# A change to a kernel

A Trainium2 kernel in Tile. Each change is traced through the code before it is run; then its result is given, and at the end why.

## The inputs

From the reference program:

~~~python
D_MODEL = 1024
BATCH = 1
SEQ = 512
DEPTH = 1
CTX_LEN = 256
GRID_W = 64
MIX_W = 2 * D_MODEL
SSD_HEADDIM = 64
SSD_W = 3 * MIX_W // 4
SSD_HEADS = SSD_W // SSD_HEADDIM
SSD_GROUPS = 4
SSD_HPG = SSD_HEADS // SSD_GROUPS
SSD_STATE = 128
SSD_CONV = 5
SSD_CHUNK = 128
CONV_CH = SSD_W + 2 * SSD_GROUPS * SSD_STATE
XBCDT_COLS = CONV_CH + 2 * SSD_HEADS
POOL_W = MIX_W - SSD_W
POOL_WINDOWS = (2, 4, 8, 16)
POOL_GROUPS = len(POOL_WINDOWS)
POOL_GW = POOL_W // POOL_GROUPS
IN_COLS = XBCDT_COLS + SSD_W + POOL_W
N_EXPERTS = 32
TOP_K = 4
D_FF = D_MODEL
SWIGLU_ALPHA = 1.702
SWIGLU_LIMIT = 7.0
MOE_BLOCK = 128
RMS_EPS = 1e-6
kernel_name = "hybrid_ssd_pool_moe_prefix_dit"
_drawn_inputs = setup_inputs
def setup_inputs(seed: int = 0) -> dict:
    key = jax.random.key(seed)
    ks = jax.random.split(key, 25)
    f32 = jnp.float32
    def nrm(k, shape, s):
        return jax.random.normal(k, shape, f32) * s
    dt0 = jnp.exp(jax.random.uniform(ks[10], (DEPTH, 2, SSD_HEADS), f32,
                                     math.log(1e-3), math.log(1e-1)))
    return {
        "x": nrm(ks[0], (BATCH, SEQ, D_MODEL), 1.0),
        "c": nrm(ks[1], (BATCH, D_MODEL), 1.0),
        "ctx": nrm(ks[2], (BATCH, CTX_LEN, D_MODEL), 1.0),
        "c_ctx": nrm(ks[3], (D_MODEL,), 1.0),
        "w_mod": nrm(ks[4], (DEPTH, D_MODEL, 6 * D_MODEL), 0.5 * D_MODEL ** -0.5),
        "b_mod": nrm(ks[5], (DEPTH, 6 * D_MODEL), 0.01),
        "norm1_w": 1.0 + nrm(ks[6], (DEPTH, D_MODEL), 0.02),
        "norm2_w": 1.0 + nrm(ks[7], (DEPTH, D_MODEL), 0.02),
        "w_in": nrm(ks[8], (DEPTH, D_MODEL, IN_COLS), D_MODEL ** -0.5),
        "conv_w": nrm(ks[9], (DEPTH, SSD_CONV, CONV_CH), SSD_CONV ** -0.5),
        "conv_b": nrm(ks[11], (DEPTH, CONV_CH), 0.01),
        "dt_bias": dt0 + jnp.log(-jnp.expm1(-dt0)),
        "a_log": jnp.log(jax.random.uniform(ks[12], (DEPTH, 2, SSD_HEADS), f32, 1.0, 16.0)),
        "d_skip": 1.0 + nrm(ks[13], (DEPTH, SSD_HEADS), 0.1),
        "ssd_norm_w": 1.0 + nrm(ks[14], (DEPTH, SSD_W), 0.02),
        "pool_w": nrm(ks[15], (DEPTH, POOL_GROUPS, POOL_GW, POOL_GW), POOL_GW ** -0.5),
        "pool_scale": 1.0 + nrm(ks[16], (DEPTH, POOL_W), 0.1),
        "w_out": nrm(ks[17], (DEPTH, MIX_W, D_MODEL), MIX_W ** -0.5),
        "router_w": nrm(ks[18], (DEPTH, D_MODEL, N_EXPERTS), D_MODEL ** -0.5),
        "router_b": nrm(ks[19], (DEPTH, N_EXPERTS), 0.01),
        "w1": nrm(ks[20], (DEPTH, N_EXPERTS, D_MODEL, 2 * D_FF), D_MODEL ** -0.5),
        "b1": nrm(ks[21], (DEPTH, N_EXPERTS, 2 * D_FF), 0.01),
        "w2": nrm(ks[22], (DEPTH, N_EXPERTS, D_FF, D_MODEL), D_FF ** -0.5),
        "b2": nrm(ks[23], (DEPTH, N_EXPERTS, D_MODEL), 0.01),
        "final_norm_w": 1.0 + nrm(ks[24], (D_MODEL,), 0.02),
    }
def setup_inputs(seed=0):
    import zlib
    import numpy as np
    out = dict(_drawn_inputs(seed))
    spreads = {}
    factors = {'ctx': 5.267,
     'c_ctx': 4.696,
     'b_mod': 2.959,
     'norm1_w': 4.801,
     'norm2_w': 10.602,
     'conv_b': 22.606,
     'd_skip': 200.0,
     'ssd_norm_w': 17.826,
     'pool_scale': 3.118,
     'router_b': 22.143,
     'b1': 25.575,
     'b2': 64.0,
     'final_norm_w': 22.306}
    for name, (base, spread) in spreads.items():
        noise = np.random.default_rng([zlib.crc32(name.encode()), seed]).standard_normal(out[name].shape)
        drawn = base * np.exp(spread * noise) if base else spread * noise
        out[name] = jnp.asarray(drawn.astype(out[name].dtype))
    for name, factor in factors.items():
        out[name] = (out[name] * factor).astype(out[name].dtype)
    return out
~~~

## The kernel

This version passes the check below. Parts that the changes do not touch are left out, as marked.

~~~python
import numpy as np
import concourse.bass as bass
from concourse import mybir
F32 = mybir.dt.float32
F32R = mybir.dt.float32r
BF16 = mybir.dt.bfloat16
I32 = mybir.dt.int32
U32 = mybir.dt.uint32
AF = mybir.ActivationFunctionType
ALU = mybir.AluOpType
AX = mybir.AxisListType
PSUM = bass.MemoryType.PSUM
DRAM = bass.MemoryType.DRAM
P = 128
D = 1024
KT = D // P
T = 512
# ... lines 18 to 24 left out
GW = HPG * HD
SSD_W = H * HD
COL_B = SSD_W
COL_C = COL_B + G * P
COL_DT = COL_C + G * P
COL_Z = COL_DT + 2 * H
COL_U = COL_Z + SSD_W
E = 32
FF = 1024
EPS = 1e-6
# ... lines 35 to 44 stand in the diff
    parts = {
        "ident": k == l,
        "up": k <= l,
        "ones": np.ones((P, P)),
    }
    cols = np.zeros((P, 16), np.float32)
    cols[:, 0] = np.arange(P)
    cols[:, 1] = T + np.arange(P)
    cols[:, 2] = -(T + np.arange(P))
    cols[:, 3] = np.arange(P) % E
    cols[:, 4] = np.arange(P) + 1
    parts["cols"] = cols
    parts["eid"] = np.broadcast_to(np.arange(E)[None, :], (P, E))
# ... lines 58 to 67 left out
    parts["iota1"] = np.broadcast_to(np.arange(1, P + 1)[None, :], (P, P))
    parts["rankp"] = np.broadcast_to(np.array(RANK)[None, :], (P, E))
    rows = np.zeros((P, 2, P), np.float32)
    rows[:E, 0, :] = np.arange(E)[:, None]
    rows[:E, 1, :] = np.array([sum(c) for c in CAPS])[:, None]
    parts["erow"] = rows[:, 0]
    parts["crow"] = rows[:, 1]
    at = 0
    arrs = []
    CONST["cuts"] = ("lowr", "pool2", "iota1")
    for n, a in parts.items():
        a = np.asarray(a, np.float32)
        CONST[n] = (at, at + a.shape[1])
        at += a.shape[1]
        arrs.append(a)
    return np.ascontiguousarray(np.concatenate(arrs, axis=1))
def mixer_and_moe(tc, a):
    nc = tc.nc
    SC, VE, PO, PE, SP = nc.scalar, nc.vector, nc.gpsimd, nc.tensor, nc.sync
    def c_(name):
        lo, hi = CONST[name]
        i = sum(lo >= c for c in CUTS[1:])
        return cons[i][:, lo - CUTS[i]:hi - CUTS[i]]
    CUTS = [0] + [CONST[n][0] for n in CONST["cuts"]] + [a["consts"].shape[1]]
# ... lines 92 to 106 left out
    def raw_tile(shape):
        return strm.tile(shape, F32, name="raw", tag="raw", bufs=RAW)
    cs_scr = dram.tile([2, NT, 32, P], F32, name="cs_scr")
    mod_scr = dram.tile([4, D], F32, name="mod_scr")
    h2_scr = dram.tile([T, D], F32, name="h2_scr")
    acc_scr = dram.tile([T, D], F32, name="acc_scr")
# ... lines 113 to 116 left out
    def as_rows(src):
        return src.rearrange("o (r p) -> (o r) p", p=P) if len(src.shape) == 2 else \
            src.rearrange("(r p) -> r p", p=P)
    ident = c_("ident")
    SP.dma_start(rows0[0:8, :], as_rows(a["c"]))
    SC.dma_start(ident, a["consts"][:, 0:P])
# ... lines 123 to 127 left out
    at = 0
    for src, n in ((a["norm1_w"], 8), (a["b_mod"][:, 0:2 * D], 16), (a["conv_b"], 20),
                   (a["ssd_norm_w"], 12), (a["pool_scale"], 4)):
        small.append((rows1[at:at + n, :], as_rows(src)))
# ... lines 132 to 138 left out
    TAGS = (("y", 2), ("y", 2), ("act", 1), ("ah", 1), ("xh", 1), ("al", 1), ("xl", 1), ("g2", 1))
    phx = tc.alloc_tile_pool(name="phx", bufs=1, side="right", reuse_waits="tile")
    hx = [phx.tile([P, 2, T], F32R, name=f"hx{i}", tag=t, bufs=n) for i, (t, n) in enumerate(TAGS)]
# ... lines 142 to 144 left out
    def row_of(t, k):
        return t[k // 2][:, k % 2, :] if isinstance(t, list) else t[:, k, :]
# ... lines 147 to 151 left out
    hch = phc.tile([P, KT, TC], F32R, name="hch")
    hcl = phc.tile([P, KT, TC], F32R, name="hcl")
    pst = tc.alloc_tile_pool(name="pst", bufs=1, side="left", reuse_waits="tile")
    xt = pst.tile([P, NT + NTC, D], F32, name="xt")
# ... lines 156 to 158 left out
    PE.transpose(tp0[:, 0:16], rows0, ident[0:16, 0:16])
# ... lines 160 to 163 left out
    sil = cst.tile([P, KT, 2], F32, name="sil")
    VE.tensor_scalar(sil.rearrange("p k two -> p two k"), s2.rearrange("p (two k) -> p two k", two=2),
                     0.5, None, op0=ALU.mult)
    sil4 = cst.tile([P, KT, 4], F32R, name="sil4")
    VE.tensor_copy(sil4[:, :, 0:2], sil)
    VE.tensor_tensor(sil4[:, :, 2:4], sil, sil4[:, :, 0:2].bitcast(F32), op=ALU.subtract)
# ... lines 170 to 172 left out
    def small_vectors():
        tp1 = bank("S")
        PE.transpose(tp1[:, 0:60], rows1, ident[0:60, 0:60])
        VE.tensor_copy(pv1, tp1[:, 0:60])
        tp2 = bank("S")
        PE.transpose(tp2[:, 0:100], rows2, ident[0:100, 0:100])
# ... lines 179 to 183 left out
    def split_weights(r, shape):
        hi = strm.tile(shape, F32R, name="hi", tag="hi", bufs=HLB)
        lo = strm.tile(shape, F32R, name="lo", tag="lo", bufs=HLB)
        SC.activation(hi, r, AF.Copy)
        flip[0] += 1
        e = PO if POOL_EVERY[0] and flip[0] % POOL_EVERY[0] == 0 else VE
        e.tensor_tensor(lo, r, hi.bitcast(F32), op=ALU.subtract)
# ... lines 191 to 193 left out
    for k in range(KT):
        for h in range(2):
            r = raw_tile([P, D])
            wdma = SP.dma_start(r, wm[:, k, h * D:(h + 1) * D])
            hi, lo = split_weights(r, [P, D])
            for i, w in enumerate((hi, lo)):
                for j in range(2):
                    last = PE.matmul(modp[2 * h + j][0:4, :], lhsT=sil4[:, k, :], rhs=w[:, j * T:(j + 1) * T],
                                     start=(k == 0 and i == 0), stop=(k == KT - 1 and i == 1))
# ... lines 203 to 210 left out
    def load_pair(cols, kk):
        if ahead and ahead[0][0] == (cols, kk):
            return ahead.pop(0)[1:]
        r = raw_tile([P, 2, T])
        at = 0
        for col, w in cols:
# ... lines 217 to 227 left out
    then = [[(con[:, P:], con_src[:, P:])], [scan_con], [pool_con, (pw, a["pool_w"].rearrange("o g i f -> i (o g) f"))]]
    with tc.issue_after(last.ins):
# ... lines 230 to 232 left out
    mrow = pst.tile([4, 2 * D], F32, name="mrow")
    for j in range(4):
        if j % 2:
            SC.activation(mrow[:, j * T:(j + 1) * T], modp[j][0:4, :], AF.Copy)
# ... lines 237 to 239 left out
    for j in range(16):
        PE.transpose(mtp[:, 4 * j:4 * j + 4], mrow[:, j * P:(j + 1) * P], ident[0:4, 0:4])
    modv = cst.tile([P, 16, 2], F32, name="modv")
    mparts = mtp[:, 0:64].rearrange("p (j t) -> p j t", t=4)
    VE.tensor_tensor(modv, mparts[:, :, 2:4], pv1[:, 8:24].unsqueeze(2).broadcast_to([P, 16, 2]), op=ALU.add)
    VE.tensor_tensor(modv, modv, mparts[:, :, 0:2], op=ALU.add)
    sc = cst.tile([P, KT, 2], F32, name="sc")
    VE.scalar_tensor_tensor(sc, modv[:, 8:16, :], 1.0,
                            pv1[:, 0:8].unsqueeze(2).broadcast_to([P, KT, 2]),
# ... lines 249 to 259 left out
    for lo, n, which, oh_, ol_ in ((NT, NTC, 1, hch, hcl), (0, NT, 0, hxh, hxl)):
        for k in range(KT):
            tp = bank("S")
# ... lines 263 to 272 left out
    pa = tc.alloc_tile_pool(name="pctx", bufs=1, side="left", reuse_waits="tile")
# ... lines 274 to 278 left out
        hi, lo = load_cols(col)
# ... lines 280 to 285 left out
    def token_major(cols, xh_, xl_, bks):
        for kk in range(KT // 2):
# ... lines 288 to 293 left out
            for i in range(2):
                k = 2 * kk + i
                for c, bk in enumerate(bks):
                    sl = slice(c * P, (c + 1) * P)
# ... lines 298 to 307 left out
    def z_block(j, pool, name):
        js = slice(j * T, (j + 1) * T)
        for c, bk in enumerate(token_major(((COL_Z + j * T, T),), hxh, hxl, [bank("A") for _ in range(NT)])):
# ... lines 311 to 314 left out
        SC.activation(ac, src, AF.Identity, scale=cw[:, 2, ct:ct + 1], bias=cb[:, ct:ct + 1])
# ... lines 316 to 321 left out
        at = pg.tile([P, 2, T], F32, name="at", bufs=3)
# ... lines 323 to 327 left out
        VE.scalar_tensor_tensor(out, tt, 1.0, ac, op0=ALU.add, op1=ALU.mult)
    def to_tokens(src, dst, n):
        tp = bank("S")
# ... lines 331 to 345 left out
    def mod_row(q):
# ... lines 347 to 361 left out
        br = pa.tile([P, D], F32, name="mraw", bufs=3)[0:1, :]
# ... lines 363 to 372 left out
    def ctx_conv(g, ctxp):
        xc = pa.tile([P, NTC, T], F32, name="xc", bufs=2)
        for j2 in range(2):
            tp = bank("S")
# ... lines 377 to 396 left out
            tp = bank("S")
# ... lines 398 to 436 left out
    VE.tensor_tensor(t1, t1, t0, op=ALU.min)
    SC.activation(t1, t1, AF.Exp)
    VE.tensor_scalar(t2, t1, 1.0, None, op0=ALU.add)
# ... lines 440 to 442 left out
    VE.tensor_tensor(t3, t3, t2, op=ALU.mult)
    VE.tensor_tensor(t1, t1, t3, op=ALU.subtract)
    VE.scalar_tensor_tensor(dt, t0, 0.0, t1, op0=ALU.max, op1=ALU.add)
# ... lines 446 to 451 left out
    F, B = slice(0, H), slice(H, 2 * H)
# ... lines 453 to 460 left out
    VE.tensor_tensor(wdec, wdec, dt, op=ALU.mult)
# ... lines 462 to 474 left out
    VE.tensor_tensor(nb, nb, cpv, op=ALU.subtract)
# ... lines 476 to 478 left out
    PE.matmul(cpv, lhsT=c_("ones"), rhs=la[:, 0:NT, :], start=True, stop=True, skip_group_check=True)
# ... lines 480 to 493 left out
    pa = tc.alloc_tile_pool(name="pa", bufs=1, side="left", reuse_waits="tile")
    ssq = cst.tile([P, NT, G], F32, name="ssq")
    grp = {}
    def start_group(g):
        grp[g] = dict(bt=pg.tile([P, T], F32, name="bt", bufs=2),
                      btok=pa.tile([P, NT, P], F32, name="btok", bufs=2),
                      xh=pa.tile([P, NT, GW], F32, name="xh", bufs=2),
# ... lines 501 to 529 left out
    def scan(g, c):
# ... lines 531 to 533 left out
        bt, ctile, xh, sb, sf = q["bt"], q["ctile"], q["xh"], q["sb"], q["sf"]
# ... lines 535 to 539 left out
            row = pa.tile([P, HPG, P], F32, name="row", bufs=ROWB)
# ... lines 541 to 553 left out
        VE.tensor_tensor(m, m, rows[1], op=ALU.add)
# ... lines 555 to 574 left out
        VE.tensor_tensor(ysl, ysl, yc, op=ALU.mult)
        SC.activation(yc, ysl, AF.Square, accum_out=ssq[:, c, g:g + 1])
# ... lines 577 to 582 left out
            ts[3] = pg.tile([P, 4, 2 * P], F32R, name=f"cat{n}03", tag="at", bufs=3)
        with tc.issue_after(newest[0].ins):
            ubk = token_major(((COL_U, T),), hxh, hxl, [bank("A") for _ in range(NT)])
        for c, bk in enumerate(ubk):
# ... lines 587 to 612 left out
    sums = {}
    def out_proj(pr, kks, n=1):
# ... lines 615 to 638 left out
        def wmul(kk, c):
            hi, lo = ws[kk]
            sl = slice(c % 2 * P, (c % 2 + 1) * P)
# ... lines 642 to 699 left out
    for c in range(NT):
# ... lines 701 to 704 left out
        if c % 2 == 0:
            SC.activation(yt[c], yt[c], AF.Copy, scale=rst[:, c:c + 1])
        else:
            VE.tensor_scalar(yt[c], yt[c], rst[:, c:c + 1], None, op0=ALU.mult)
    for pr in range(2):
        cath, catl = cat[pr]
        for k2 in range(6):
            tp = bank("S")
            for i in range(2):
                kk = 2 * k2 + i
                for c in range(2):
                    PE.transpose(tp[:, (2 * i + c) * P:(2 * i + c + 1) * P],
                                 yt[2 * pr + c][:, kk * P:(kk + 1) * P], ident)
            for i in range(2):
                kk = 2 * k2 + i
                w = ssdw[:, kk:kk + 1]
                src = tp[:, i * 2 * P:(i + 1) * 2 * P]
                SC.activation(cath[kk // 4][:, kk % 4, :], src, AF.Copy, scale=w)
                VE.scalar_tensor_tensor(catl[kk // 4][:, kk % 4, :], src, w, cath[kk // 4][:, kk % 4, :].bitcast(F32),
                                        op0=ALU.mult, op1=ALU.subtract)
# ... lines 725 to 729 left out
    late_rows = [phx.tile([P, D], F32, name=n, tag=t, bufs=b) for n, (t, b) in
                 zip(("x10", "x11", "x12", "x13", "g1", "sh2", "sc2", "g2"), TAGS)]
    x1, (g1, sh2, sc2, g2) = late_rows[0:4], late_rows[4:8]
    pc = tc.alloc_tile_pool(name="pc", bufs=1, side="right", reuse_waits="tile")
    lcon = con_tile(pc)
    gate = pc.tile([P, NT, E], F32, name="gate")
# ... lines 736 to 745 left out
    rw = pd.tile([P, KT, E], F32, name="rw")
# ... lines 747 to 755 left out
    PE.transpose(mc[:, 0:16], mrow2, ident[0:16, 0:16])
# ... lines 757 to 759 left out
    for k in range(KT):
        PE.matmul(rbp[0:1, 0:E], lhsT=mcol[:, k:k + 1], rhs=rw[:, k, :], start=(k == 0), stop=(k == KT - 1))
# ... lines 762 to 767 left out
    VE.tensor_tensor(rw, rw, mcol[:, 8:16].unsqueeze(2).broadcast_to([P, KT, E]), op=ALU.mult)
    acc_w = []
    def normed(c):
        h2 = pd.tile([P, D], F32, name="h2", bufs=2)
# ... lines 772 to 780 left out
    def route(c):
        junk = pd.tile([P, D], F32, name="h2", bufs=2)
        SC.activation(junk, x1[c], AF.Square, accum_out=s2s[:, c:c + 1])
        VE.tensor_scalar(s2s[:, c:c + 1], s2s[:, c:c + 1], 1.0 / D, EPS, op0=ALU.mult, op1=ALU.add)
        PO.tensor_tensor(r2s[:, c:c + 1], s2s[:, c:c + 1], halfneg[:, 0:1], op=ALU.pow)
        h2t = pd.tile([P, KT, P], F32, name="h2t", bufs=1)
        for hh in range(2):
            tp = bank("S")
            for k in range(4):
                PE.transpose(tp[:, k * P:(k + 1) * P], x1[c][:, (hh * 4 + k) * P:(hh * 4 + k + 1) * P], ident)
            o = h2t[:, hh * 4:(hh + 1) * 4, :].rearrange("p k t -> p (k t)")
            if hh or c >= H2T:
                SC.activation(o, tp, AF.Copy)
            else:
                VE.tensor_copy(o, tp)
        lg = bank("S")
        for k in range(KT):
            PE.matmul(lg[:, 0:E], lhsT=h2t[:, k, :], rhs=rw[:, k, :], start=(k == 0), stop=(k == KT - 1))
# ... lines 799 to 812 left out
        VE.tensor_tensor(oh, c_("eid").unsqueeze(1).broadcast_to([P, 4, E]),
                         idf.unsqueeze(2).broadcast_to([P, 4, E]), op=ALU.is_equal)
        VE.tensor_reduce(mask[:, c, :], oh.rearrange("p k e -> p e k"), axis=AX.X, op=ALU.add)
        tops[c] = ex, sm, oh
    def gates(c):
# ... lines 818 to 820 left out
        VE.tensor_tensor(oh, oh, ex.unsqueeze(2).broadcast_to([P, 4, E]), op=ALU.mult)
        VE.tensor_reduce(gate[:, c, :], oh.rearrange("p k e -> p e k"), axis=AX.X, op=ALU.add)
    rkm = pc.tile([P, NT, E], F32, name="rkm")
# ... lines 824 to 828 left out
    for c in range(NT):
        VE.tensor_copy(rc_[:, c, 0:1], c_("cols")[:, 0:1])
        VE.memset(rc_[:, c, 1:2], float(c * P))
    VE.memset(rc_[:, :, 2:3], 1.0)
    cols = c_("cols")
    def slot_tokens(ts, n, pool, pre):
        ix = pool.tile([P, n], F32, name=pre + "ix")
        VE.tensor_tensor(ix, ts[:, :, 0], ts[:, :, 1], op=ALU.add)
        VE.scalar_tensor_tensor(ix, ts[:, :, 2], cols[:, 2:3], ix, op0=ALU.mult, op1=ALU.add)
        VE.tensor_scalar(ix, ix, cols[:, 1:2], None, op0=ALU.add)
# ... lines 839 to 847 left out
    def table(c):
# ... lines 849 to 858 left out
        VE.tensor_tensor(hot2, c_("iota1").unsqueeze(1).broadcast_to([P, 2, P]),
                         rkm[:, c, 0:2].unsqueeze(2).broadcast_to([P, 2, P]), op=ALU.is_equal)
        for e in range(2):
            PE.matmul(tab[:, FT + 3 * e:FT + 3 * e + 3], lhsT=hot2[:, e, :], rhs=rc_[:, c, :],
                      start=(c == 0 and e == 0), stop=(c == NT - 1), skip_group_check=True)
# ... lines 864 to 867 left out
        ts = pc.tile([P, 2, 3], F32, name="fts")
        VE.tensor_copy(ts, tab[:, FT:FT + 6].rearrange("p (e s) -> p e s", s=3))
        ix = slot_tokens(ts, 2, pc, "f")
        ixa = pc.tile([P, 2], I32, name="ixa")
        last = VE.tensor_copy(ixa, ix)
        first.append((ixa, last))
        for i in acc_w[2:]:
            tc.add_manual_dep(i.ins, last.ins.name, mybir.DependencyInfo(
                mybir.DependencyClass.Sync, mybir.DependencyReason.DATA), reason="the first rows go ahead")
        lead_in(ixa)
        with tc.issue_after(last.ins):
            slots(c - 1)
            slots(c)
    def slots(c):
# ... lines 882 to 884 left out
        VE.tensor_copy(R[:, :, 0:3], rc_[:, c, :].unsqueeze(1).broadcast_to([P, E, 3]))
        VE.tensor_copy(R[:, :, 3], gate[:, c, :])
        VE.tensor_tensor(gd, gate[:, c, :], R[:, :, 3], op=ALU.subtract)
        VE.tensor_copy(R[:, :, 4], gd)
        VE.tensor_tensor(gd, gd, R[:, :, 4], op=ALU.subtract)
        VE.tensor_copy(R[:, :, 5], gd)
        EB = 8
        for eb in range(E // EB):
            hot = pd.tile([P, EB, P], BF16, name="hot", bufs=2)
            VE.tensor_tensor(hot, c_("iota1").unsqueeze(1).broadcast_to([P, EB, P]),
                             rkm[:, c, eb * EB:(eb + 1) * EB].unsqueeze(2).broadcast_to([P, EB, P]),
                             op=ALU.is_equal)
            for i in range(EB):
                e = eb * EB + i
# ... lines 899 to 915 stand in the diff
    W = 2 * FF
    turn = [0, 0]
    loads = [0]
    own = [(strm, SR)]
    ring = [(pcat, RC)] * 3 + [(strm, SR)] * SR + [(pcat, RC)] * (RC - 3)
    hring = [(strm, "hi", "lo", SH)] * SH + [(pcat, "hl", "hl", 2)]
    def after(i, j, how, why):
# ... lines 923 to 927 left out
    def ring_load(src):
# ... lines 929 to 932 left out
        i = SP.dma_start(r if len(src.shape) == 2 else r.rearrange("p (k n) -> p k n", k=2), src)
# ... lines 934 to 938 left out
    def ring_split(r):
        pool, th, tl, n = hring[turn[1] % len(hring)]
        hi = pool.tile([P, W], F32R, name="hi", tag=th, bufs=n)
        lo = pool.tile([P, W], F32R, name="lo", tag=tl, bufs=n)
        turn[1] += 1
        ia = SC.activation(hi, r, AF.Copy)
        i = VE.tensor_tensor(lo, r, hi.bitcast(F32), op=ALU.subtract)
# ... lines 946 to 955 left out
    def w1_pair(e, kk, h):
        return pair(of_expert(a["w1"][0], e)[:, h * FF:(h + 1) * FF], kk)
    def w2_pair(e, kk):
        return pair(of_expert(a["w2"][0], e), kk)
    def gather(t, col, m):
        PO.indirect_dma_start(out=t[0:m, :], out_offset=None, in_=h2_scr,
                              in_offset=bass.IndirectOffsetOnAxis(ap=col[0:m, :], axis=0),
# ... lines 963 to 968 stand in the diff
            tp = tbank()
            for k in range(4):
                PE.transpose(tp[:, k * P:k * P + m], src[0:m, (h * 4 + k) * P:(h * 4 + k + 1) * P],
                             ident[0:m, 0:m])
            o = hi[:, h * 4:(h + 1) * 4, 0:m]
            v = tp.rearrange("p (k t) -> p k t", k=4)[:, :, 0:m]
            SC.activation(o, v, AF.Copy)
            VE.tensor_tensor(lo[:, h * 4:(h + 1) * 4, 0:m], v, o.bitcast(F32), op=ALU.subtract)
        return hi, lo
    xgs = [pc.tile([P, D], F32, name=f"xg{i}") for i in range(2)]
# ... lines 979 to 981 left out
    def lead_in(ixa):
        for p in range(2):
            gather(xgs[p], ixa[:, p:p + 1], CAPS[p][0])
        for i in range(LEAD):
            lead.append(ring_split(ring_load(w1_piece(0, i))))
        lead.append(transposed(xgs[0], CAPS[0][0], pc, "x", 1, lambda: bank("S")))
    between.update(row_loads())
    for pr in range(2):
        cs_ = (2 * pr, 2 * pr + 1)
        op = out_proj(pr, ks[4 * (pr == 0):], 2)
        for c in cs_:
            for h in range(2):
                hs = slice(h * T, (h + 1) * T)
# ... lines 995 to 1000 left out
    psa = moe(tc, a, c_, cst, psa, psb, phx, pc, pd, g2, b1h, b2h, msum[:, NT - 1, :], gate, rkm, tab, *first[0], table_out,
              acc_scr, halfneg, ring, ring_raw, ring_load, ring_split, w1_piece, w1_pair, w2_pair, gather, transposed, xgs,
              lead)
    pc.release()
# ... lines 1005 to 1012 left out
SELB = 2
# ... lines 1014 to 1040 left out
GLIMIT = float(np.float32(LIMIT / (1.0 + np.exp(-ALPHA * LIMIT))))
def moe(tc, a, c_, cst, psa, psb, phx, pc, pd, g2, b1h, b2h, msum, gate, rkm, tab, ixa, last, table_out, acc_scr, halfneg,
        ring, raw, load, split, w1_piece, w1_pair, w2_pair, gather_, transposed_, xgs, lead):
    nc = tc.nc
    SC, VE, PO, PE, SP = nc.scalar, nc.vector, nc.gpsimd, nc.tensor, nc.sync
    ident = c_("ident")
    cols = c_("cols")
    eid = c_("eid")
    late = tc.issue_after(last.ins)
    late.__enter__()
    ix, gt = table_out(tab, E, pd, "m", pc)
    cp = psb.tile([P, T], F32, name="S", tag="S", bufs=4)
    PE.matmul(cp[:, 0:E], lhsT=c_("ones"), rhs=msum, start=True, stop=True)
    cnt = pc.tile([P, E], F32, name="cnt")
    VE.tensor_copy(cnt, cp[:, 0:E])
    cp = psb.tile([P, T], F32, name="S", tag="S", bufs=4)
    PE.matmul(cp[0:E, 0:1], lhsT=msum, rhs=c_("ones")[:, 0:1], start=True, stop=True)
    cntc = pc.tile([E, 1], F32, name="cntc")
    VE.tensor_copy(cntc, cp[0:E, 0:1])
    pd.release()
    pm = tc.alloc_tile_pool(name="pm", bufs=1, side="right", reuse_waits="tile")
    ring += [(pm, RX)] * RX
# ... lines 1063 to 1066 left out
            return psa.tile([P, 1024], F32, name="A", tag="A", bufs=2)
        return psb.tile([P, 512], F32, name="S", tag="S", bufs=4)
    nx = [0]
    def gathered(col, m):
        nx[0] += 1
        t = xgs[nx[0] % 2]
        if nx[0] > 1:
            gather_(t, col, m)
# ... lines 1075 to 1099 stand in the diff
        g = pm.tile([P, n], F32, name="sg", bufs=SGB)[0:m, :]
        u = pm.tile([P, n], F32, name="su", bufs=SUB)[0:m, :]
        SC.activation(g, v[:, :, 0], AF.Gelu_apprx_sigmoid)
        if plus:
            VE.tensor_scalar(u, v[:, :, 1], plus, 1.0 + LIMIT, op0=ALU.add, op1=ALU.min)
            VE.tensor_scalar(u, u, 1.0 - LIMIT, None, op0=ALU.max)
        else:
            VE.tensor_scalar(u, v[:, :, 1], 1.0 + LIMIT, 1.0 - LIMIT, op0=ALU.min, op1=ALU.max)
        VE.scalar_tensor_tensor(out[0:m, :], g, GLIMIT, u, op0=ALU.min, op1=ALU.mult)
    def finish(banks, m, gcol, icol):
        y = phx.tile([P, D], F32, name="y", bufs=2)
        for h in range(2):
            hs = slice(h * 512, (h + 1) * 512)
            VE.scalar_tensor_tensor(y[0:m, hs], banks[h][0:m, :], gcol[0:m, :], g2[0:m, hs],
                                    op0=ALU.mult, op1=ALU.mult)
        PO.indirect_dma_start(out=acc_scr, out_offset=bass.IndirectOffsetOnAxis(ap=icol[0:m, :], axis=0),
                              in_=y[0:m, :], in_offset=None, bounds_check=T - 1, oob_is_err=False,
                              compute_op=ALU.add)
        return y
    def expert(p):
        if p < 2:
            return p
        return nc.values_load(permi[0][0:1, p:p + 1], engines=[mybir.EngineType.SP], min_val=0, max_val=E - 1)
    def after(i, j, why):
# ... lines 1124 to 1130 stand in the diff
            hi, lo = split(load(w2_pair(e, kk)))
            for i in range(2):
                q = slice(i * D, (i + 1) * D)
# ... lines 1134 to 1144 stand in the diff
            self.at = 0
        def tile(self, shape, dtype, name):
            n = int(np.prod(shape[1:]))
            w = n if dtype != BF16 else n // 2
            if self.at + w > KT * P:
                self.spaces.pop(0)
                self.at = 0
            v = self.spaces[0][0:shape[0], self.at:self.at + w]
            self.at += w
            if dtype == BF16:
                v = v.bitcast(BF16)
            axes = "abcd"[:len(shape) - 1]
            return v.rearrange(f"p ({' '.join(axes)}) -> p {' '.join(axes)}", **dict(zip(axes[1:], shape[2:]))) \
                if len(shape) > 2 else v
    def extra_table(sel, base, pool, pre):
        w = pool.tile([P, NT, E], F32, name=pre + "w")
        col = pool.tile([P, 2, NT], F32, name=pre + "col")
        for i, src in enumerate((rkm, gate)):
            VE.tensor_tensor(w, src, sel.unsqueeze(1).broadcast_to([P, NT, E]), op=ALU.mult)
            VE.tensor_reduce(col[:, i, :], w, axis=AX.X, op=ALU.add)
        VE.tensor_scalar(col[:, 0, :], col[:, 0, :], base, None, op0=ALU.subtract)
        R1 = pool.tile([P, NT, 1, 6], BF16, name=pre + "R")
        for c in range(NT):
            VE.tensor_copy(R1[:, c, :, 0], cols[:, 0:1])
            VE.memset(R1[:, c, :, 1], float(c * P))
# ... lines 1170 to 1173 left out
        VE.tensor_tensor(d, g_, R1[:, :, 0, 3], op=ALU.subtract)
        VE.tensor_copy(R1[:, :, 0, 4], d)
        VE.tensor_tensor(d, d, R1[:, :, 0, 4], op=ALU.subtract)
        VE.tensor_copy(R1[:, :, 0, 5], d)
        o1 = pool.tile([P, NT, P], BF16, name=pre + "o")
        for c in range(NT):
            VE.tensor_scalar(o1[:, c, :], c_("iota1"), col[:, 0, c:c + 1], None, op0=ALU.is_equal)
# ... lines 1181 to 1191 left out
    selm, permi, ixi, gtp, ev, evi, novi, ix2, gt2 = ([] for _ in range(9))
    def order():
# ... lines 1194 to 1198 left out
        sc_ = float(2 * E)
        VE.scalar_tensor_tensor(key, cnt[0:E, :], sc_, eid[0:E, :], op0=ALU.mult, op1=ALU.subtract)
        VE.tensor_scalar(key[:, 0:2], eid[0:E, 0:2], -1.0, -sc_, op0=ALU.mult, op1=ALU.add)
        VE.scalar_tensor_tensor(kc, cntc, sc_, cols[0:E, 0:1], op0=ALU.mult, op1=ALU.subtract)
        VE.tensor_scalar(kc[0:2, :], cols[0:2, 0:1], -1.0, -sc_, op0=ALU.mult, op1=ALU.add)
        VE.tensor_scalar(key, key, kc[:, 0:1], None, op0=ALU.is_gt)
        VE.tensor_reduce(rank, key, axis=AX.X, op=ALU.add)
        VE.tensor_scalar(M, c_("rankp")[0:E, :], rank[:, 0:1], None, op0=ALU.is_equal)
        bt_ = bank("T")
        PE.matmul(bt_[:, 0:E], lhsT=c_("erow")[0:E, :], rhs=M, start=True, stop=True)
        perm = pc.tile([P, E], F32, name="perm")
        VE.tensor_copy(perm, bt_[:, 0:E])
        permi.append(pc.tile([P, E], I32, name="permi"))
        VE.tensor_copy(permi[0], perm)
        selm.append(pc.tile([P, E], F32, name="selm"))
        VE.tensor_scalar(selm[0], perm, cols[:, 3:4], None, op0=ALU.is_equal)
        def transposed_small(src, rows, n):
            tp = bank("T")
            PE.transpose(tp[0:n, 0:rows], src, ident[0:rows, 0:rows])
            o = ar.tile([n, rows], F32, name="sm")
            VE.tensor_copy(o, tp[0:n, 0:rows])
            return o
        def placed(src, lhs, name, dt_):
            bt_ = bank("T")
            PE.matmul(bt_[:, 0:E], lhsT=lhs, rhs=src, start=True, stop=True)
            o = pc.tile([P, E], dt_, name=name)
            VE.tensor_copy(o, bt_[:, 0:E])
            return o
        ixi.append(placed(M, transposed_small(ix, P, E), "ixi", I32))
        gtp.append(placed(M, transposed_small(gt, P, E), "gtp", F32))
        cape = placed(transposed_small(M, E, E), c_("crow")[0:E, :], "cape", F32)
        big = ar.tile([P, E], F32, name="selx")
        VE.tensor_scalar(big, eid, perm[:, MID:MID + 1], None, op0=ALU.is_equal)
        base1 = pc.tile([P, 1], F32, name="base1")
        VE.memset(base1, float(CAPS[MID][0]))
        o1, R1 = extra_table(big, base1[:, 0:1], ar, "o")
        i2, g2_ = extra_out(o1, R1, bank("T"), pc, "x")
        ix2.append(i2)
        gt2.append(g2_)
        over = ar.tile([P, E], F32, name="over")
        VE.tensor_tensor(over, cnt, cape, op=ALU.subtract)
# ... lines 1240 to 1242 left out
        for b in range(NB):
            VE.tensor_scalar(fl[:, b, :], over, float(P * b), None, op0=ALU.is_gt)
            VE.tensor_scalar(bj[:, b, :], cape, float(P * b), None, op0=ALU.add)
        VE.tensor_copy(ej, eid.unsqueeze(1).broadcast_to([P, NB, E]))
# ... lines 1247 to 1250 left out
        VE.tensor_tensor_scan(pos, flf, zer, 0.0, op0=ALU.add, op1=ALU.add)
        VE.tensor_tensor(pos, pos, flf, op=ALU.mult)
        nov = ar.tile([P, 1], F32, name="nov")
        VE.tensor_reduce(nov, flf, axis=AX.X, op=ALU.add)
        novi.append(pc.tile([P, 2], I32, name="novi"))
# ... lines 1256 to 1258 left out
        for i, t in enumerate((ej, bj)):
            VE.scalar_tensor_tensor(zer, pos, cols[:, 4:5], t.rearrange("p b e -> p (b e)"),
                                    op0=ALU.is_equal, op1=ALU.mult, accum_out=evc[:, i:i + 1])
        evd = ar.tile([P, 2, NS], F32, name="evd")
        for i in range(2):
            VE.tensor_scalar(evd[:, i, :], ident[:, 0:NS], evc[:, i:i + 1], None, op0=ALU.mult)
        ep = bank("T")
        PE.matmul(ep[:, 0:2 * NS], lhsT=c_("ones"), rhs=evd.rearrange("p i s -> p (i s)"), start=True, stop=True)
        ev.append(pc.tile([P, 2, NS], F32, name="ev"))
        VE.tensor_copy(ev[0], ep[:, 0:2 * NS].rearrange("p (i s) -> p i s", i=2))
        evi.append(pc.tile([P, NS], I32, name="evi"))
        VE.tensor_copy(evi[0], ev[0][:, 0, :])
    def next_x(p):
        if p >= E:
            return None
        m = CAPS[p][0]
# ... lines 1275 to 1281 stand in the diff
        if p != MID:
            x = nxt
            two = [bank("B") for _ in range(2)]
            bks = [b for t in two for b in halves(t)]
# ... lines 1286 to 1303 stand in the diff
            ms = CAPS[p]
            xs = [nxt, gathered(ix2[0][:, 0:1], ms[1])]
            acts = [phx.tile([P, FF], F32, name="act", bufs=1), phx.tile([P, FF], F32, name="act2", tag="y", bufs=2)]
            sl = selector(p)
            for h in range(2):
                two = [bank("B") for _ in range(2)]
                for kk in range(KT // 2):
                    hi, lo = split(load(w1_pair(e, kk, h)))
                    for i in range(2):
# ... lines 1313 to 1326 stand in the diff
    SP.dma_start(fw, a["final_norm_w"].partition_broadcast(P))
    p, [(act, m, gcol, icol)], sl = pend
    tok = pc.tile([P, 1], F32, name="tok")
    VE.tensor_copy(tok, icol)
    spare = {}
    def half(dt_=F32):
        if not spare.get(dt_):
            t = raw()
            t = t if dt_ is F32 else t.bitcast(dt_)
            spare[dt_] = [t[:, 0:D], t[:, D:]]
        return spare[dt_].pop(0)
    marks = half(F32R)
    place = marks[:, 0:NT * P].rearrange("p (c t) -> p c t", c=NT)
    unit = marks[:, NT * P:(NT + 1) * P]
    for c in range(NT):
        VE.tensor_scalar(place[:, c, :], c_("iota1"), float(c * P - 1), tok[:, 0:1], op0=ALU.add, op1=ALU.is_equal)
    VE.tensor_copy(unit, ident)
    bk = [bank("C") for _ in range(2)]
    for kk in range(KT // 2):
        hi, lo = split(load(w2_pair(ids[p], kk)))
        for i in range(2):
            prod(bk, m, act, 2 * kk + i, hi[:, i * D:(i + 1) * D], lo[:, i * D:(i + 1) * D])
    tot, sums = [], []
    for c in range(NT):
        tot.append(half())
        SP.dma_start(tot[c], acc_scr[c * P:(c + 1) * P, :])
    def others(c):
        sums.append(halves(bank("B")) if c < 2 else [bank("C") for _ in range(2)])
        parts = [(ident, tot[c])]
        if c not in WHOLE:
            hi, lo = [half(F32R) for _ in range(2)]
            x = SC.activation(hi, tot[c], AF.Copy)
            if c >= NT - LATE_HI:
                after(x, last, "the last rows go ahead")
            (PO if c in TOTP else VE).tensor_tensor(lo, tot[c], hi.bitcast(F32), op=ALU.subtract)
            parts = [(unit, hi), (unit, lo)]
        for j in range(2):
            for i, (u, v) in enumerate(parts):
# ... lines 1365 to 1371 stand in the diff
        v, h_, l_ = [t[0:m, j * 512:(j + 1) * 512] for t in (y, yh, yl)]
        last = SC.activation(h_, v, AF.Copy)
        VE.tensor_tensor(l_, v, h_.bitcast(F32), op=ALU.subtract)
    for c in range(NT - LATE_HI, NT):
        others(c)
    i = None
    for c in range(NT):
        for j in range(2):
            for t in (yh, yl):
                x = PE.matmul(sums[c][j], lhsT=place[0:m, c, :], rhs=t[0:m, j * 512:(j + 1) * 512], start=False,
                              stop=(t is yl))
                if i is not None and CHAIN:
# ... lines 1384 to 1387 left out
    for c in range(NT):
        o = phx.tile([P, D], F32, name="y", tag="y", bufs=2)
        for j in range(2):
            SC.activation(o[:, j * 512:(j + 1) * 512], sums[c][j], AF.Square, scale=D ** -0.5,
# ... lines 1392 to 1394 left out
        for j in range(2):
            hs = slice(j * 512, (j + 1) * 512)
# ... lines 1397 to 1400 left out
    with tc.For_i(0, nf, 1) as _:
        with tc.For_i(0, nv, 1) as s:
# ... lines 1403 to 1405 left out
            es = pm.tile([P, 2], F32, name="es")
            VE.tensor_copy(es[:, 0:1], ev[0][:, 0, bass.ds(s, 1)])
            VE.tensor_copy(es[:, 1:2], ev[0][:, 1, bass.ds(s, 1)])
            sel = ar.tile([P, E], F32, name="osel")
            VE.tensor_scalar(sel, eid, es[:, 0:1], None, op0=ALU.is_equal)
            o1, R1 = extra_table(sel, es[:, 1:2], ar, "o")
            ii, gg = extra_out(o1, R1, bank("C"), pm, "o")
            x = gathered(ii[:, 0:1], P)
            two = [bank("B") for _ in range(2)]
            bks = [b for t in two for b in halves(t)]
            for k in range(KT):
                hi, lo = split(load(w1_piece(esp, k)))
                prod(bks, P, x, k, hi, lo, k == KT - 1)
# ... lines 1419 to 1422 left out
            for h in range(2):
                v = hb[:, h * 1024:(h + 1) * 1024]
                VE.tensor_tensor(v, two[h], brow[:, h * 1024:(h + 1) * 1024], op=ALU.add)
# ... lines 1426 to 1428 left out
            bks = C("o", [(aT, P, gg, ii[:, 0:1])])[0]
# ... lines 1430 to 1432 left out
            for j in range(2):
                VE.tensor_tensor(hb[:, j * 512:(j + 1) * 512], bks[j], brow[:, j * 512:(j + 1) * 512], op=ALU.add)
# ... lines 1435 to 1438 left out
        for c in range(NT):
            t = half()
            SP.dma_start(t, acc_scr[c * P:(c + 1) * P, :])
            o = phx.tile([P, D], F32, name="y", bufs=2)
            SC.activation(o, t, AF.Square, accum_out=sst[:, c:c + 1])
            VE.tensor_scalar(sst[:, c:c + 1], sst[:, c:c + 1], 1.0 / D, EPS, op0=ALU.mult, op1=ALU.add)
# ... lines 1445 to 1447 left out
    pm.release()
# ... lines 1449 to 1452 left out
def kernel(**inputs):
# ... lines 1454 to 1458 left out
    for name in _INS + ["consts"]:
        v = constants() if name == "consts" else np.ascontiguousarray(inputs[name])
        arrays[f"in_{name}_dram"] = v
        args[name] = nc.dram_tensor(f"in_{name}_dram", v.shape, mybir.dt.from_np(v.dtype), kind="ExternalInput").ap()
    args["out"] = nc.dram_tensor("out_0_dram", (1, T, D), F32, kind="ExternalOutput").ap()
# ... lines 1464 to 1467 left out
~~~

## The check

Each version is built for the chip and then run in the instruction-level simulator with its race detector on. The run must end, and the outputs must be finite and agree with the reference within bounds. A version can fail by a data race, a semaphore race, a deadlock, NaN or inf, wrong values, a read of memory that it has not written, or a refusal by the build. The simulator fills memory that was never written with NaN and refuses most reads of bytes that still belong to an earlier tile. Tile gives a tile its slot at its first write; tiles of one tag take their slots in the order in which the code first writes them, while other ready work may be reordered; a deadlock over slots is found when the kernel is built.

## Change 1, to the kernel above

~~~diff
--- before.py
+++ after.py
@@ -35,10 +35,12 @@
 WINDOWS = (2, 4, 8, 16)
 GRID = 64
 CONST = {}
-MID = 14
-RANK = [30, 31] + list(range(1, 13)) + [0] + list(range(13, 30))
-CAPS = [(128,), (128,)] + [(128,)] * 4 + [(112,)] * 4 + [(96,)] * 4 + [(128, 96)] + \
-    [(80,)] * 5 + [(72,)] * 6 + [(56,)] * 6
+LT = 64
+MID = 16
+RANK = [30, 31] + [1, 15, 2, 16, 3, 17, 4, 18, 5, 19, 6, 20, 7, 21, 0, 22, 8, 23, 9, 24, 10, 25, 11, 26, 12, 27, 13, 28,
+                   14, 29]
+CAPS = [(128,), (128,)] + [(LT,) if r > 14 else (128, LT) if r == 0 else (128,) if r < 5 else (112,) if r < 9 else
+                           (96,) if r < 13 else (80,) for r in RANK[2:]]
 def constants():
     k = np.arange(P)[:, None]
     l = np.arange(P)[None, :]
@@ -899,17 +901,17 @@
                 PE.matmul(tab[:, e * 6:(e + 1) * 6], lhsT=hot[:, i, :], rhs=R[:, e, :],
                           start=False, stop=(c == NT - 1), skip_group_check=True)
     b1h = pc.tile([P, D], F32R, name="b1h")
-    b2h = pc.tile([2 * E, D], F32R, name="b2h")
+    b2h = pc.tile([P, D], F32R, name="b2h")
     def load_biases():
         for dst, src in ((b1h, a["b1"][0]), (b2h, a["b2"][0])):
-            n = dst.shape[0]
+            n = P if dst is b1h else 2 * E
             br = ring_raw()[:, 0:D]
             for i in range(n // E):
                 SP.dma_start(br[i * E:(i + 1) * E, :], src[:, i // 2 * D:(i // 2 + 1) * D])
             if dst is b1h:
                 odd = br.rearrange("p (n two) -> p n two", two=2)[:, :, 1]
                 VE.tensor_scalar(odd, odd, 1.0, None, op0=ALU.add)
-            SC.activation(dst, br[0:n, :], AF.Copy)
+            SC.activation(dst[0:n, :], br[0:n, :], AF.Copy)
             for i in range(1, n // E, 2):
                 q = slice(i * E, (i + 1) * E)
                 VE.tensor_tensor(dst[q, :], br[q, :], dst[q, :].bitcast(F32), op=ALU.subtract)
@@ -963,6 +965,15 @@
                               bounds_check=T - 1, oob_is_err=False)
         return t
     def transposed(src, m, pool, name, bufs, tbank):
+        if m == LT:
+            both = pool.tile([P, KT, 2, LT], F32R, name=name + "h", tag=name + "h", bufs=bufs)
+            tp = tbank()
+            for k in range(KT):
+                PE.transpose(tp[:, k * LT:(k + 1) * LT], src[0:LT, k * P:(k + 1) * P], ident[0:LT, 0:LT])
+            v = tp.rearrange("p (k t) -> p k t", k=KT)
+            SC.activation(both[:, :, 0, :], v, AF.Copy)
+            VE.tensor_tensor(both[:, :, 1, :], v, both[:, :, 0, :].bitcast(F32), op=ALU.subtract)
+            return (both.rearrange("p k i t -> p k (i t)"),)
         hi = pool.tile([P, KT, P], F32R, name=name + "h", tag=name + "h", bufs=bufs)
         lo = pool.tile([P, KT, P], F32R, name=name + "l", tag=name + "l", bufs=bufs)
         for h in range(2):
@@ -1075,25 +1086,54 @@
         return transposed(t, m, "x", 1, (pc, phx)[nx[0] % 2])
     def transposed(src, m, name, bufs, pool=None):
         return transposed_(src, m, pool or phx, name, bufs, lambda: bank("T"))
+    slt = [pm.tile([P, P], F32R, name=f"slt{i}") for i in range(2)]
+    for t in slt:
+        VE.tensor_copy(t[LT:P, LT:P], ident[LT:P, LT:P])
     def selector(p):
-        sl = pm.tile([P, P], F32R, name="sel", bufs=SELB)
+        if CAPS[p][-1] == LT:
+            sl = slt[p % 2]
+            SC.activation(sl[0:LT, :], selm[0][0:LT, p:p + 1].broadcast_to([LT, P]), AF.Copy)
+            SC.activation(sl[LT:P, 0:LT], selm[0][LT:P, p:p + 1].broadcast_to([LT, LT]), AF.Copy)
+            if len(CAPS[p]) == 1:
+                return sl, sl
+        sw = pm.tile([P, P], F32R, name="sel", bufs=SELB)
         if p < 2:
-            VE.tensor_scalar(sl, cols[:, 3:4].broadcast_to([P, P]), float(p), None, op0=ALU.is_equal)
+            VE.tensor_scalar(sw, cols[:, 3:4].broadcast_to([P, P]), float(p), None, op0=ALU.is_equal)
         else:
-            VE.tensor_copy(sl, selm[0][:, p:p + 1].broadcast_to([P, P]))
-        return sl
+            VE.tensor_copy(sw, selm[0][:, p:p + 1].broadcast_to([P, P]))
+        return sw, (sl if CAPS[p][-1] == LT else None)
     def halves(t):
         return [t[:, 0:512], t[:, 512:1024]]
-    def bias_mm(banks, m, sl, src, h=0):
+    def rest(banks):
+        if len(banks) == 1:
+            SC.activation(b2h[LT:P, :], banks[0][LT:P, :], AF.Copy)
+        else:
+            for j, bk in enumerate(banks):
+                SC.activation(b2h[LT:P, j * 512:(j + 1) * 512], bk[LT:P, :], AF.Copy)
+    def bias1(t, m, sl, h):
         q = slice(2 * E * h, 2 * E * (h + 1))
+        for j, bk in enumerate(halves(t)):
+            js = slice(j * 512, (j + 1) * 512)
+            PE.matmul(bk[0:m, :], lhsT=sl[m == LT][q, 0:m], rhs=b1h[q, js], start=False, stop=True,
+                      skip_group_check=(m == LT))
+            if m == LT:
+                PE.matmul(bk[0:m, :], lhsT=sl[1][LT:P, LT:P], rhs=b2h[LT:P, js], start=False, stop=True,
+                          skip_group_check=True)
+    def bias2(banks, m, sl):
         for j, bk in enumerate(banks):
-            PE.matmul(bk[0:m, :], lhsT=sl[q, 0:m], rhs=src[q, j * 512:(j + 1) * 512], start=False, stop=True)
+            js = slice(j * 512, (j + 1) * 512)
+            if m == LT:
+                PE.matmul(bk[0:m, :], lhsT=sl[1][:, LT:P], rhs=b2h[:, js], start=False, stop=True,
+                          skip_group_check=True)
+            else:
+                PE.matmul(bk[0:m, :], lhsT=sl[0][0:2 * E, 0:m], rhs=b2h[0:2 * E, js], start=False, stop=True)
     def prod(banks, m, x, k, hi, lo, last=False):
-        xh, xl = x
-        for i, (u, v) in enumerate(((xh, hi), (xl, hi), (xh, lo))):
+        n = P if m == LT else m
+        ps = ((x[0], hi), (x[0], lo)) if m == LT else ((x[0], hi), (x[1], hi), (x[0], lo))
+        for i, (u, v) in enumerate(ps):
             for j, bk in enumerate(banks):
-                PE.matmul(bk[0:m, :], lhsT=u[:, k, 0:m], rhs=v[:, j * 512:(j + 1) * 512], start=(k == 0 and i == 0),
-                          stop=(last and i == 2))
+                PE.matmul(bk[0:n, :], lhsT=u[:, k, 0:n], rhs=v[:, j * 512:(j + 1) * 512], start=(k == 0 and i == 0),
+                          stop=((last or m == LT and k == KT - 1) and v is lo))
     def swiglu(t, m, out, plus=0.0):
         v = t[0:m, :].rearrange("p (n two) -> p n two", two=2)
         n = 512
@@ -1124,7 +1164,7 @@
         tc.add_manual_dep(i.ins, j.ins.name, mybir.DependencyInfo(
             mybir.DependencyClass.NoSync, mybir.DependencyReason.DATA), reason=why)
     ids = {}
-    def C(p, blocks, sl=None):
+    def C(p, blocks, sl=None, hooks=()):
         e = ids[p]
         bks = [[bank("C") for _ in range(2)] if i == 0 else halves(bank("B")) for i in range(len(blocks))]
         for kk in range(KT // 2):
@@ -1134,11 +1174,18 @@
                 k = 2 * kk + i
                 for (act, m, gcol, icol), bk in zip(blocks, bks):
                     prod(bk, m, act, k, hi[:, q], lo[:, q], sl is None and k == KT - 1)
+            for f in hooks[kk:kk + 1]:
+                f()
+        if sl is None:
+            return bks
         for (act, m, gcol, icol), bk in zip(blocks, bks):
-            if sl is not None:
-                bias_mm(bk, m, sl, b2h)
+            if m == LT:
+                rest(bk)
+        def end():
+            for (act, m, gcol, icol), bk in zip(blocks, bks):
+                bias2(bk, m, sl)
                 finish(bk, m, gcol, icol)
-        return bks
+        return end
     class Arena:
         def __init__(self):
             self.spaces = [phx.tile([P, KT * P], F32, name="arena", tag=t, bufs=1) for t in ("ah", "al")]
@@ -1275,7 +1322,7 @@
         return gathered(ixa[:, p:p + 1] if p < 2 else ixi[0][:, p:p + 1], m)
     nxt = lead[LEAD]
     late.__exit__(None, None, None)
-    pend = None
+    pend = end = None
     for p in range(E):
         e = ids[p] = expert(p)
         m = CAPS[p][0]
@@ -1286,18 +1333,33 @@
             for k in range(KT):
                 hi, lo = lead[k] if p == 0 and k < LEAD else split(load(w1_piece(e, k)))
                 prod(bks, m, x, k, hi, lo)
+                if k == 0 and end is not None:
+                    end()
+                    end = None
                 if k == 2:
                     nxt = next_x(p + 1)
                 if p == 0 and k == ORDER_AT:
                     order()
             sl = selector(p)
-            for h in range(2):
-                bias_mm(halves(two[h]), m, sl, b1h, h)
             act = phx.tile([P, FF], F32, name="act", bufs=1)
-            for h in range(2):
+            def first_half(h):
+                bias1(two[h], m, sl, h)
                 swiglu(two[h], m, act[:, h * 512:(h + 1) * 512])
-            if pend is not None:
-                C(*pend)
+            def then():
+                first_half(0)
+                rest([two[1]])
+            if m == LT:
+                rest([two[0]])
+                if pend is not None:
+                    end = C(*pend, [then, lambda: first_half(1)])
+                else:
+                    then()
+                    first_half(1)
+            else:
+                for h in range(2):
+                    first_half(h)
+                if pend is not None:
+                    end = C(*pend)
             aT = transposed(act, m, "a", 1)
             pend = (p, [(aT, m, gtp[0][:, p:p + 1], ixi[0][:, p:p + 1])], sl)
         else:
@@ -1313,14 +1375,18 @@
                         q = slice(i * FF, (i + 1) * FF)
                         for j in range(2):
                             prod(halves(two[j]), ms[j], xs[j], 2 * kk + i, hi[:, q], lo[:, q])
+                    if kk == 0 and end is not None:
+                        end()
+                        end = None
+                rest([two[1]])
                 for i in range(2):
-                    bias_mm(halves(two[i]), ms[i], sl, b1h, h)
+                    bias1(two[i], ms[i], sl, h)
                     swiglu(two[i], ms[i], acts[i][:, h * 512:(h + 1) * 512])
                 if h == 0 and pend is not None:
-                    C(*pend)
+                    end = C(*pend)
             aT0 = transposed(acts[0], ms[0], "a", 1)
             aT1 = transposed(acts[1], ms[1], "x", 1, (pc, phx)[nx[0] % 2])
-            C(p, [(aT0, ms[0], gtp[0][:, p:p + 1], ixi[0][:, p:p + 1]), (aT1, ms[1], gt2[0], ix2[0][:, 0:1])], sl)
+            C(p, [(aT0, ms[0], gtp[0][:, p:p + 1], ixi[0][:, p:p + 1]), (aT1, ms[1], gt2[0], ix2[0][:, 0:1])], sl)()
             pend = None
             nxt = next_x(p + 1)
     fw = xgs[nx[0] % 2]
@@ -1365,7 +1431,9 @@
                 PE.matmul(sums[c][j], lhsT=u, rhs=v[:, j * 512:(j + 1) * 512], start=(i == 0), stop=False)
     for c in range(NT - LATE_HI):
         others(c)
-    bias_mm(bk, m, sl, b2h)
+    if m == LT:
+        rest(bk)
+    bias2(bk, m, sl)
     y = finish(bk, m, gcol, icol)
     yh, yl = [half(F32R) for _ in range(2)]
     for j in range(2):
~~~

### Trace

1. The hunks, in order.
- Constants: `LT = 64`, `MID = 16`, new `RANK` and `CAPS`.
- `load_biases`: `b2h` grows to `[P, D]`, and only rows `0:n` are written.
- `transposed`: for `m == LT`, one `[P, KT, 2, LT]` tile under tag `name + "h"` and one PSUM bank.
- `slt`, `selector`, `rest`, `bias1`, `bias2`, `prod`: two persistent selector tiles; `b2h[64:128]` becomes scratch; stacked hi/lo products.
- `C`: takes hooks and returns a deferred `end`.
- Main loop: `end()` runs at `k == 0` of the next expert; LT experts interleave through hooks.
- MID branch: `rest`, `bias1`, deferred `end`.
- Tail: `rest(bk)`, `bias2`.

2. Constants. `RANK[2:]` has 30 entries. Positions 2 to 15 hold 1, 15, ..., 7, 21, and position 16 holds rank 0, which equals `MID` and gets `(128, 64)`. Odd positions 3 to 31 hold ranks 15 to 29 and get `(64,)`. Even positions get 128, 112, 96 or 80. Position 31 is LT, so the tail takes `rest(bk)`. Counts average 512·4/32 = 64 and the router bias has a spread of about 0.22, so rank 15 may exceed 64. `cape` derives from `crow = sum(c)`, so the excess goes to the overflow loop, whose call `C("o", ...)` has `sl is None` and still receives `bks`. Its `prod` has `m = P` and ends on `v is lo` as before.

3. `transposed` for LT. Eight transposes of 64 columns fill 512 columns of one bank. `both` is 8·2·64·4 = 4096 bytes, the size of the old `hi`. After the rearrange, `u[:, k, 0:128]` is hi tokens then lo tokens. Output partitions 0:64 hold xh·(hi+lo) and 64:128 hold xl·(hi+lo). The first matmul of each bank has `start` over all four quadrants.

4. Arithmetic of `bias1` and `bias2`. `rest` copies PSUM rows 64:128 into `b2h[64:128]`. `sl[1][LT:P, LT:P]` is the identity block written once at `slt` creation, so the second matmul adds xl·w into partitions 0:64. For h = 1, `sl[1][64:128, 0:64]` holds `selm` rows 64:128 against `b1h[64:128]`. In `bias2`, `sl[1][:, LT:P]` is selector on rows 0:64 and identity on rows 64:128, against bias hi/lo rows and the scratch. The bits remain set after `stop`, so these matmuls accumulate. The values are consistent.

5. Scratch order for p = 3, LT, with pend = 2. Program order is `rest([two[0]])`, C(2) pair 0, `first_half(0)` (reads the scratch), `rest([two[1]])`, pair 1, `first_half(1)`. Expert 2 is not LT, so C writes no scratch. At p = 4, C(3) calls `rest(bk)`, and `end()` reads it at p = 5, `k == 0`, before `rest([two[0]])` of p = 5. At MID, `end` is None (run at p = 15's `k == 0` for C(13); C(14)'s `end` runs at `kk == 0`, h = 0), and C(15)'s `end` runs at h = 1, `kk == 0`, ahead of `rest([two[1]])`. Every read precedes the next overwrite, and these SBUF accesses are on one tracked tile.

6. `slt` lifetime. All single-LT experts are odd and use `slt[1]`. Is it overwritten before `bias2` of the earlier one? `bias2` for expert 3 runs in `end()` at p = 5, `k == 0`, and `selector(5)` follows the k loop. MID uses `slt[0]`. Expert 15's `bias2` runs inside p = 16, before `selector(17)`. The order holds.

7. Slots. `sel` has two buffers. `selector(0)`, `(1)`, `(2)`: expert 0's `end` runs at p = 2, `k == 0`, before `selector(2)` writes, so slot 0 is free. At MID, `act2` takes a `y` slot at h = 0 and the `finish` of expert 15 takes the other at h = 1. The `finish` of expert 14 came earlier and releases on its DMA. `B` tiles release after `swiglu`, and `C` banks after `end()`, which precedes the next C. At p = 31, `end = C(30)` is returned after the hooks.

8. That last point needs following. At p = 31, `m == LT` and pend is expert 30, so `end = C(*pend, [then, ...])` is set and the loop finishes. Who calls it? The calls to `end()` in the diff stand in the non-MID k loop at `k == 0` and in the MID branch at `kk == 0`. After the loop the code reads `fw = xgs[nx[0] % 2]` (the last context line of the hunk), then `SP.dma_start(fw, ...)` (line 1327 of the old file), `p, [(act, m, gcol, icol)], sl = pend`, the marks, `bk = [bank("C") ...]`, the w2 loop and the loads of `acc_scr`. These lines are printed without gaps up to `others`, and the final hunk adds only `rest(bk)` and `bias2(bk, m, sl)`. No `end()` appears. In the old code `C(*pend)` at p = 31 ran `bias_mm` and `finish` for expert 30 at once.

9. Consequence. Position 30 holds rank 14 with cap 80, a middle expert with roughly 60 tokens. Its `bias2` and `finish` are never traced, so its output is never added into `acc_scr`. About 60 of 512 tokens lose one of four expert terms. The hidden norm weight is near 10.6, so activations are large, and `b2` is scaled by 64. The missing term is of the order of the MoE output itself. The result is finite and wrong.

10. Is something met earlier? The two `C` banks of expert 30 are written with `stop` never set, since `last` is False and `m` is 80, and they are never read. Their last accessor is a matmul, so the slots release. The tail's `bk` takes `C` slots and opens with `start=True`. If the same bank is reused while the earlier group is still open, a group check could object; `skip_group_check` shows that such a check exists. The rule of the check is not printed. The tail holds `bk` plus four more `C` tiles in `others(2)` and `others(3)`, so reuse is likely.

11. Row tiles in `bias1`. For LT and h = 0, the first matmul uses rows 0:64 and the second rows 64:128, both writing `bk[0:64]` back to back. The Trainium skill, "PSUM — Partial Sum Buffer", says two TensorE writes from different row tiles of one tiling mode into one bank and quadrant collide, and that it is up to software to synchronise them. For j = 0 the second matmul waits on `rest`, while the first may issue earlier. The first matmul also has to wait for `rest`, which reads the same bank, so both become ready together. This conflict is real at p = 3 and comes before step 9's fault in time. For h = 1 both use rows 64:128 and do not conflict.

12. Operands and space. ScalarE broadcast reads start at partitions 0 and 64, PSUM to SBUF copies keep their partitions, and the output is F32R as in `split_weights`. Space grows by 1 KiB for `slt`; `b2h` has the same bytes per partition. The total cannot be formed.

13. Weighing. The dropped `end` for expert 30 is certain on every schedule and gives finite wrong values, but only at the final comparison. The row-tile pair in `bias1` at h = 0 is met first, at p = 3: two 64-row tiles of one mode write the same bank and quadrants with only queue order between them, on every LT expert. An open-group objection is possible and later. The forecast is a PSUM bank conflict, with wrong values as the next outcome if the pair goes unreported.

Verdict before the run: it fails with a data race (chance of passing: 4 in 100).

### Result

The version failed with a data race.

~~~text
PsumBankConflict: PSUM bank conflict (core 0): PE WRITE(A_5979) and the earlier PE WRITE(A_5979) both use PSUM bank 0, partitions 0-31, and nothing orders them: the earlier instruction is PE instruction #2952 and engine PE is only synchronized with PE instructions through #2941. PSUM collision: two Tensor Engine matmuls from different row tiles (stationary operands at SBUF partitions 0 and 64, tiling mode 64x128) write the same PSUM bank quadrant (partitions 0-63 and 0-63) without ordering. The PE array runs different row tiles of one tiling mode concurrently; on trn2 this is NRT error 1004 (PSUM_COLLISION) at 4 or more fp32 columns per matmul and silently wrong sums at 1-2 columns.
Prior Instruction I-6144 :  PE Matmult wait:S[Activation_49]>=572 out=[dt.float32@A_5979_set:[[1024, 64], [1, 512]]] in=[dt.float32r@b1h_4148_set:[[1024, 64], [1, 512]], dt.float32r@slt1_5124_set:[[128, 64], [1, 64]]] start_tensor_calc=False stop_tensor_calc=True tile_size=(64, 64) tile_position=(0, 0) 
Current Instruction I-6145 :  PE Matmult out=[dt.float32@A_5979_set:[[1024, 64], [1, 512]]] in=[dt.float32r@b2h_4149_set+65536:[[1024, 64], [1, 512]], dt.float32r@slt1_5124_set+8256:[[128, 64], [1, 64]]] start_tensor_calc=False stop_tensor_calc=True tile_size=(64, 64) tile_position=(64, 0) 
~~~

## Trying a fix

Step 11 found it: PE instruction #2952 is `bias1`'s `b1h` product at h = 0 on `slt1`, I-6145 the scratch product, both on `A_5979`; `rest` must separate them. Step 8's missing `end()` after position 31 is mended too.

~~~diff
--- before.py
+++ after.py
@@ -1111,5 +1111,5 @@
             for j, bk in enumerate(banks):
                 SC.activation(b2h[LT:P, j * 512:(j + 1) * 512], bk[LT:P, :], AF.Copy)
-    def bias1(t, m, sl, h):
+    def bias0(t, m, sl, h):
         q = slice(2 * E * h, 2 * E * (h + 1))
         for j, bk in enumerate(halves(t)):
@@ -1117,5 +1117,10 @@
             PE.matmul(bk[0:m, :], lhsT=sl[m == LT][q, 0:m], rhs=b1h[q, js], start=False, stop=True,
                       skip_group_check=(m == LT))
-            if m == LT:
+        if m == LT:
+            rest([t])
+    def bias1(t, m, sl):
+        if m == LT:
+            for j, bk in enumerate(halves(t)):
+                js = slice(j * 512, (j + 1) * 512)
                 PE.matmul(bk[0:m, :], lhsT=sl[1][LT:P, LT:P], rhs=b2h[LT:P, js], start=False, stop=True,
                           skip_group_check=True)
@@ -1344,11 +1349,13 @@
             act = phx.tile([P, FF], F32, name="act", bufs=1)
             def first_half(h):
-                bias1(two[h], m, sl, h)
+                if m != LT:
+                    bias0(two[h], m, sl, h)
+                bias1(two[h], m, sl)
                 swiglu(two[h], m, act[:, h * 512:(h + 1) * 512])
             def then():
                 first_half(0)
-                rest([two[1]])
+                bias0(two[1], m, sl, 1)
             if m == LT:
-                rest([two[0]])
+                bias0(two[0], m, sl, 0)
                 if pend is not None:
                     end = C(*pend, [then, lambda: first_half(1)])
@@ -1379,7 +1386,8 @@
                         end()
                         end = None
-                rest([two[1]])
                 for i in range(2):
-                    bias1(two[i], ms[i], sl, h)
+                    bias0(two[i], ms[i], sl, h)
+                for i in range(2):
+                    bias1(two[i], ms[i], sl)
                     swiglu(two[i], ms[i], acts[i][:, h * 512:(h + 1) * 512])
                 if h == 0 and pend is not None:
@@ -1390,4 +1398,5 @@
             pend = None
             nxt = next_x(p + 1)
+    end()
     fw = xgs[nx[0] % 2]
     SP.dma_start(fw, a["final_norm_w"].partition_broadcast(P))
~~~

The `b1h` product now precedes `rest`, whose ScalarE read of the same bank waits for it, and the identity product waits for the scratch that `rest` writes, so a semaphore chain parts the row tiles. No space is added, and the scratch keeps its order. The final `end()` holds two `C` banks a little longer. Risks are a bank wait that Tile places by bytes only, and a later group or slot fault so far hidden. Chance of passing: 72 in 100.

The patched version passed the check.

The run confirms that `rest` between the two products orders the row tiles; the patched version was not run on a chip. This cures the fault. Given up is part of an overlap: the scratch copy now waits for the `b1h` product too. The final `end()` restores `bias2` and `finish` of position 30, but no run tested that hunk alone, so it rests on the code. The printed code shows no further place to mend.

## Why change 1 failed

The rule is in the message and in the Trainium skill, "PSUM — Partial Sum Buffer": different row tiles of one tiling mode run concurrently and must not write one bank and quadrant unsynchronised. Before the change, the selector matmuls for the two values of `h` wrote different tiles: `two[0]` and `two[1]`, or at `MID` a new pair for each `h`. By that page a chip would raise error 1004 at 512 columns (not run). A deferred `end` also needs a call after the loop.

The trace in hindsight. Step 11 decided it, with the right pair and rule; the wait on I-6144 fits its claim that the first matmul also waits for `rest`. Its earlier clause, "while the first may issue earlier", is false, as its next sentence concedes. Step 5 has one false clause: "At MID, `end` is None". On entry it holds the `end` of position 14, set at p = 15 and called at `h = 0`, `kk == 0`. Step 8's uncalled `end` is real in the code; step 9's wrong values were not shown by a run, and "roughly 60 tokens" was a guess. Of step 10, the first result shows only that the bank conflict came first, and the patched version, which calls `end()` after the loop, met no group or slot fault. Step 12's space doubt is settled, since the build succeeded.

To carry over. When a change adds a matmul that writes a PSUM bank which another matmul also writes, both with fewer than 128 rows, compare the start partitions of their operands. Different row tiles of one tiling mode on one bank and quadrant need a wait between them, for instance through another engine's read of the bank, or an explicit drain, or operands zero-padded to all 128 rows. When work is deferred to the next iteration, look for its call after the last one.
